# A change to a kernel

A Trainium2 kernel in raw Bass. Each change is traced through the code before it is run; then its result is given, and at the end why.

## The inputs

From the reference program:

~~~python
D_MODEL = 1024
BATCH = 1
SEQ = 1024
DEPTH = 1
DEC_BATCH = 8
DEC_SEQ = 1
PAST_LEN = 8192
PAGE_SIZE = 128
D_MIX = D_MODEL
ATTN_WIDTH = D_MIX // 2
S5_WIDTH = D_MIX - ATTN_WIDTH
HEAD_DIM = 64
V_DIM = 2 * HEAD_DIM
N_HEADS = ATTN_WIDTH // V_DIM
ROT_DIM = HEAD_DIM // 4
ROPE_THETA = 500000.0
Q_BLOCK = 128
S5_GROUP = 16
S5_GROUPS = S5_WIDTH // S5_GROUP
S5_STATE = 64
N_GROUPS_MOE = 4
EXP_PER_GROUP = 8
N_EXPERTS = N_GROUPS_MOE * EXP_PER_GROUP
TOP_K_IN_GROUP = 2
D_EXPERT = D_MODEL // 4
PROJ_COLS = 2 * N_HEADS * HEAD_DIM * 2 + N_HEADS * V_DIM + S5_WIDTH
EPS = 1e-5
NEG_INF = -1e30
kernel_name = "hymba_diffattn_s5_hmoe_step"
~~~

The reference program's inputs, by name, type and shape:

~~~text
x_prompt: float32 [1, 1024, 1024]
x_sample: float32 [8, 1, 1024]
cache_k: float32 [1, 640, 128, 8, 64]
cache_v: float32 [1, 640, 128, 4, 128]
state_s5_re: float32 [1, 8, 32, 64]
state_s5_im: float32 [1, 8, 32, 64]
page_table: int32 [8, 64]
ln1_g: float32 [1, 1024]
w_in: float32 [1, 1024, 2048]
lambda_q1: float32 [1, 64]
lambda_k1: float32 [1, 64]
lambda_q2: float32 [1, 64]
lambda_k2: float32 [1, 64]
subln_g: float32 [1, 128]
s5_a_re: float32 [1, 32, 64]
s5_a_im: float32 [1, 32, 64]
s5_log_dt: float32 [1, 32]
s5_b_re: float32 [1, 32, 64, 16]
s5_b_im: float32 [1, 32, 64, 16]
s5_c_re: float32 [1, 32, 16, 64]
s5_c_im: float32 [1, 32, 16, 64]
s5_d: float32 [1, 512]
w_glu: float32 [1, 512, 512]
b_glu: float32 [1, 512]
w_out: float32 [1, 1024, 1024]
ln2_g: float32 [1, 1024]
w_router_group: float32 [1, 1024, 4]
b_router_group: float32 [1, 4]
w_router_expert: float32 [1, 4, 1024, 8]
b_router_expert: float32 [1, 4, 8]
w_gate: float32 [1, 32, 1024, 256]
w_up: float32 [1, 32, 1024, 256]
w_down: float32 [1, 32, 256, 1024]
ln_f_g: float32 [1024]
~~~

## The kernel

This version passes the check below. Parts that the changes do not touch are left out, as marked.

~~~python
import numpy as np
import concourse.bass as bass
from concourse import mybir
from contextlib import ExitStack
SEQ, NB, D = 1024, 8, 1024
TT = SEQ + NB
KD = D // 128
NT = SEQ // 128
H, HD, VD = 4, 64, 128
QKW = 2 * H * HD
PROJ = 4 * QKW
NPAGE, PG = 64, 128
# ... lines 13 to 16 left out
SPP = 4
# ... lines 18 to 22 left out
NQ = 4
# ... lines 24 to 27 left out
NE, EG, NG = 32, 8, 4
DE = D // 4
CAP = 96
ROWS = CAP + NB
MORE = (SEQ - 1) // CAP
MAXT = 56
# ... lines 34 to 37 left out
GELU_C = float(np.sqrt(2.0 / np.pi))
C_ID, C_ONE, C_UP, C_MASK = 0, 128, 256, 384
C_SUM = 512
C_NEG = 640
# ... lines 42 to 48 stand in the diff
QP = 4
PARTS = GRP // QP
def psum_keys(unit):
    k, a = unit[0], unit[1:]
    first = len(a) > 1 and a[-1] == 0
    return {
# ... lines 55 to 62 left out
        "ot": [(("oT",) + a, 1)],
        "pt": [(("PT",) + a + (n,), 1) for n in range(4)] + [(("PTn",) + a, 1)],
        "bP": [(("pt",) + a, 2)], "bK": [(("kk",) + a, 2)], "bX": [(("X",) + a, 1)], "bY": [(("Y",) + a, 2)],
# ... lines 66 to 73 stand in the diff
    for x in range(NPASS):
        for t in range(TURNS):
            for g in range(2):
# ... lines 77 to 115 left out
    S, C, T, O = [], [], [], []
# ... lines 117 to 146 left out
    for i in range(NT):
        x = [(("ld3",), 9.0), (("glu", 4, 0), 2.5), (("ot", NT - 1), 1.0)]
        late += [(("out", i, a, f), half, x) for a in range(2) for f in range(2)]
        fin += [(("hn", i), 0.0, [(("out", i, 1, 1), 1.2)]), (("hs", i), 0.0, [(("hn", i), 2.8)]),
                (("hT", i), 1.0, [(("hs", i), 1.0)]), (("r", i), 0.7, [(("hT", i), 1.7)])]
# ... lines 152 to 158 stand in the diff
    k, w = unit[0], 0.128 * (unit[1] + 1) if len(unit) > 1 else 0
    return {"S": 3.0 + 3.0 * w, "T": 0.5 + 0.8 * w, "O": 0.5, "pt": 1.3, "bY": 5.0, "bP": 1.5, "bK": 1.6,
            "bX": 0.8, "q": 0.8, "k": 0.8, "v": 0.8, "hT": 1.5, "out": 1.0}.get(k, 1.0)
def make_plan():
    lists = streams()
    at = {k: 0 for k in lists}
# ... lines 165 to 176 left out
    while True:
        heads = []
        for rank, k in enumerate(lists):
# ... lines 180 to 190 left out
        ready, rank, k = min(soon, key=lambda x: x[1]) if soon else min(heads)
# ... lines 192 to 224 left out
def hymba_step(nc, io):
    f32, i32, u32 = mybir.dt.float32, mybir.dt.int32, mybir.dt.uint32
    ALU, ACT, AX = mybir.AluOpType, mybir.ActivationFunctionType, mybir.AxisListType.X
    MUL, ADD, SUB, MAX, MIN = ALU.mult, ALU.add, ALU.subtract, ALU.max, ALU.min
# ... lines 229 to 241 left out
    with ctx:
        def sb(name, shape, dt=f32):
            return ctx.enter_context(nc.sbuf_tensor(name, shape, dt))
        def sem(name):
            return ctx.enter_context(nc.semaphore(name))
        consts = sb("consts", [128, C_END])
        ident, ones = consts[:, C_ID:C_ID + 128], consts[:, C_ONE:C_ONE + 128]
# ... lines 249 to 255 stand in the diff
        ring = sb("ring", [128, RING, 512])
        dv = sb("dv", [NB, QKW])
        qpad = sb("qpad", [128, H, NB, 32])
        knT = sb("knT", [128, H, NB])
# ... lines 260 to 273 left out
        def region(base, size, pat=None, /, **kw):
            v = arena[:, base:base + size]
            return v if pat is None else v.rearrange(pat, **kw)
# ... lines 277 to 324 left out
        wout = region(9216, KD * D, "p (k n) -> p k n", k=KD)
        h2 = region(17408, 2048, "p (s n) -> p s n", s=2)
        h2T = region(19456, 2048, "p (s k n) -> p s k n", s=2, k=KD)
        wr = sb("wr", [128, KD, 36])
# ... lines 329 to 337 stand in the diff
        R = [region(b, NT * CAP, "p (t n) -> p t n", t=NT) for b in (21504, 22272)]
        TO = [region(b, NT * MAXT, "p (t n) -> p t n", t=NT) for b in (23040, 23488)]
        OH = [region(24384 + 256 * c, 256, "p (t e) -> p t e", t=NT) for c in range(2)]
        OHs = region(24896, 288, "p (t e) -> p t e", t=NT + 1)
        xmf, ringf = xm[:, :, :].rearrange("p k n -> p (k n)"), ring[:, :, :].rearrange("p a n -> p (a n)")
# ... lines 343 to 350 stand in the diff
        yg = [[w[:, 2048 * s + 1024 * c:2048 * s + 1024 * c + 1024] for c in range(2)]
              for w in (WX[2], WX[0], WX[3]) for s in range(3)]
# ... lines 353 to 355 left out
        WA = ctx.enter_context(nc.psum_tensor("WA", [128, 512 * BANKS], f32))
        W = [WA[:, 1024 * i:1024 * i + 1024] for i in range(3)]
# ... lines 358 to 388 left out
        s_hst = [sem(f"s_hst{n}") for n in range(2)]
        s_fx = sem("s_fx")
        s_rexp, s_rex2, s_oh, s_lst, s_route = (sem(x) for x in ("s_rexp", "s_rex2", "s_oh", "s_lst", "s_route"))
        m_w = [sem(f"m_w{n}") for n in range(4)]
        m_hg = [sem(f"m_hg{n}") for n in range(2)]
        m_st = [sem(f"m_st{n}") for n in range(2)]
        m_sd = [sem(f"m_sd{n}") for n in range(2)]
        m_T, m_hT, m_gu, m_th, m_he, m_heT, m_heS, m_y, m_ys = (sem(x) for x in (
# ... lines 397 to 402 left out
        def slot(*key):
            p, n = SPOT[key][0:2]
            return WA[:, 512 * p:512 * p + 512 * n]
        def filled(*key):
            return ps_full[SPOT[key][0]], SPOT[key][2]
        def full_sem(*key):
            return ps_full[SPOT[key][0]]
        def free_sem(*key):
            return ps_free[SPOT[key][0]]
        def vacant(eng, *key):
            for p, count in SPOT[key][3]:
                eng.wait_ge(ps_free[p], count)
# ... lines 415 to 420 left out
        def _(sp):
            sp.dma_start(ptab[:, :], io["page_table"]).then_inc(s_tab, 16)
            for k in range(KD):
                sp.dma_start(xm[:, k, :], io["xT"][k, :, :]).then_inc(s_xk[k], 16)
            for k in range(KD):
                sp.dma_start(w_q[:, k, :], io["w_in"][0, k, :, :]).then_inc(s_wq, 16)
            for k in range(KD):
                sp.dma_start(w_u[:, k, :], io["w_in"][3, k, :, :]).then_inc(s_wk[k], 16)
            sp.wait_ge(s_tab, 16)
            page_regs = [ctx.enter_context(sp.register(f"page{j}")) for j in range(GRP)]
            def eight(cache, first, unit, half):
                sp.load(page_regs, ptab[0:1, bass.ds(first, GRP)])
                pages = [sp.snap(x, min_val=0, max_val=POOL - 1) for x in page_regs]
                for n, j in enumerate((0, 2, 4, 6, 1, 3, 5, 7)):
                    if n % QP == 0:
                        sp.wait_ge(s_pgfree, unit * PARTS + (n // QP + 1))
# ... lines 437 to 449 left out
            def weights(e, v):
                sp.dma_start(Wgu[v], io["w_gu"][e, :, :, :].rearrange("a p k n -> p (a k) n")).then_inc(m_w[v], 16)
                sp.dma_start(Wdn[v], io["w_dn"][e, :, :, :].rearrange("a p k n -> p (a k) n")).then_inc(m_w[v], 16)
            sp.wait_ge(s_route, 1)
            weights(slice(0, 1), 0)
            sp.wait_ge(s_pgfree, RING // QP + NB * 2 * NPAGE // QP)
            weights(slice(1, 2), 1)
            sp.wait_ge(*filled("o", NT))
# ... lines 458 to 460 left out
            with sp.Fori(1, n4) as q:
                for v in range(4):
                    e = sp.value_load(plan_t[0:1, bass.ds(4 * q + v, 1)], min_val=0, max_val=NE - 1)
                    sp.wait_ge(m_y, 4 * q + (v - 3))
                    weights(bass.ds(e, 1), v)
            sp.wait_ge(s_stored, 1)
            for i in range(NT):
                for c in range(2):
                    sp.dma_start(yg[i][c], io["y_scratch"][SEQ * c + 128 * i:SEQ * c + 128 * i + 128, :]).then_inc(f_g[i], 16)
            for i in range(NT + 1):
                sp.wait_ge(f_out, i + 1)
                if i < NT:
                    sp.dma_start(io["y_p"][i, :, :], x1[:, i, :]).then_inc(f_st, 16)
                else:
                    sp.dma_start(io["y_s"], x1[0:NB, NT, :]).then_inc(f_st, 16)
            sp.wait_ge(f_st, 16 * (NT + 1))
        @block.gpsimd
        def _(gp):
            gp.dma_start(consts[:, :], io["consts"]).then_inc(s_cst, 16)
            gp.dma_start(colw[:, :], io["colw"]).then_inc(s_cst, 16)
            gp.dma_start(rope[:, :, :], io["rope"]).then_inc(s_cst, 16)
            def stats():
                gp.memset(qpad[:, :, :, :], 0.0).then_inc(s_qbd, 1)
# ... lines 484 to 491 left out
            def root(x, key):
                gp.wait_ge(s_ms, POW[key] + 1)
                gp.tensor_tensor(x, x, consts[0:x.shape[0], C_NH:C_NH + 1].to_broadcast(list(x.shape)), ALU.pow).then_inc(s_rs, 1)
# ... lines 495 to 497 left out
            def dout():
# ... lines 499 to 528 left out
            def bU(n):
# ... lines 530 to 535 left out
                src = io["u_scratch"][n, :, :, :].rearrange("(g h) s c -> h g s c", h=W5)
                smp = io["us_scratch"][n, :, :].rearrange("(g h) b -> h g b", h=W5)
                for s in range(CH):
                    r = 16 * (CH - 1 - s)
                    gp.dma_start(U[r:r + 16, :, NB:NB + NC], src[:, :, s, :]).then_inc(s_u5, 16)
# ... lines 541 to 559 left out
            def bS(n):
                gp.wait_ge(s_y5, 2 * n + 2)
                dst = io["y5_scratch"][n, :, :, :].rearrange("(g h) s c -> h g s c", h=W5)
                for s in range(CH):
                    gp.dma_start(dst[:, :, s, :], tq[16 * s:16 * s + 16, :, NB:NB + NC]).then_inc(s_yst, 16)
                gp.dma_start(io["ys_scratch"][n, :, :].rearrange("(g h) b -> h g b", h=W5), tq[0:16, :, 0:NB])\
                    .then_inc(s_yst, 16)
            def ld1():
                gp.wait_ge(s_yst, 16 * (CH + 1) * NQ)
                for n in range(NQ):
                    gp.dma_start(yT[:, n, 0:SEQ], io["y5_scratch"][n, :, :, :].rearrange("p s c -> p (s c)"))\
                        .then_inc(s_wl, 16)
                    gp.dma_start(yT[:, n, SEQ:TT], io["ys_scratch"][n, :, :]).then_inc(s_wl, 16)
# ... lines 573 to 584 left out
                gp.dma_start(x1[0:NB, NT, :], io["x_s"]).then_inc(s_x1, 16)
            def hn(i):
                root(st[:, 28 + i % 2:29 + i % 2], ("hn", i))
# ... lines 588 to 603 stand in the diff
                gp.memset(hg[0], 0.0)
                gp.drain()
                gp.wait_ge(s_route, 1)
                for n in range(2):
                    gp.wait_ge(s_hst[n], 16 * (NT // 2))
# ... lines 609 to 615 stand in the diff
            gp.wait_ge(s_pgfree, RING // QP + NB * 2 * NPAGE // QP)
            gp.memset(hg[1], 0.0)
            gp.drain()
# ... lines 619 to 621 left out
            for v in range(2, 4):
                gp.wait_ge(m_T, v - 1)
                gather(0, v)
# ... lines 625 to 635 stand in the diff
                                      bass.IndirectOffsetOnAxis(ap=rows[0:NB, c:c + 1], axis=0)).then_inc(f_g[NT], 16)
            def inv_rms(i):
                gp.wait_ge(f_ms, i + 1)
                x = st[:, i:i + 1]
                gp.tensor_tensor(x, x, consts[:, C_NH:C_NH + 1], ALU.pow).then_inc(f_rs, 1)
# ... lines 641 to 643 left out
            gp.wait_ge(s_fx, 32 * NQ)
            for n in range(2):
                gp.wait_ge(s_ust[n], 32)
                gp.wait_ge(s_hst[n], 16 * (NT // 2))
# ... lines 648 to 650 left out
        def _(act):
# ... lines 652 to 657 left out
            def dq():
# ... lines 659 to 661 left out
                act.drain().then_inc(free_sem("dp"), 1)
                act.drain().then_inc(s_dq, 1)
            def dprep():
                act.wait_ge(*filled("rep"))
                act.activation(rep, slot("rep")[:, :], ACT.Copy).then_inc(s_rep, 1)
                act.drain().then_inc(free_sem("rep"), 1)
                act.wait_ge(s_lam, 1)
                act.activation(lamt[:, 2:4], lamt[:, 0:2], ACT.Exp).then_inc(s_lam, 1)
            def dkv():
# ... lines 671 to 673 left out
                act.drain().then_inc(free_sem("dkv"), 1)
                act.drain().then_inc(s_dq, 1)
            def k(i, f):
# ... lines 677 to 686 left out
                act.activation(kbuf[i % 2], slot("k", i)[:, :], ACT.Copy, scale=rstd[:, i:i + 1]).then_inc(s_k, 1)
                act.drain().then_inc(free_sem("k", i), 1)
            def kt(i):
# ... lines 690 to 694 left out
                act.drain().then_inc(free_sem("kT", i), 1)
            def v(i, f):
# ... lines 697 to 699 left out
                act.activation(V[:, i, :], slot("v", i)[:, 0:QKW], ACT.Copy,
                               scale=rstd[:, i:i + 1]).then_inc(s_v, 1)
                act.drain().then_inc(free_sem("v", i), 1)
            def q(i, f):
# ... lines 704 to 711 left out
                act.activation(kbuf[i % 2], slot("q", i)[:, :], ACT.Copy, scale=rstd[:, i:i + 1]).then_inc(s_q, 1)
                act.drain().then_inc(free_sem("q", i), 1)
            def qt(i):
# ... lines 715 to 718 left out
                act.drain().then_inc(free_sem("qT", i), 1)
            def S(i, h):
# ... lines 721 to 725 left out
                for c in range(2):
# ... lines 727 to 730 left out
                    act.drain().then_inc(free_sem("S", i, h, c), 1)
                    act.drain().then_inc(s_exp, 1)
            def T(i, h):
# ... lines 734 to 736 left out
                act.drain().then_inc(free_sem("AT", i, h), 1)
            def ot(i):
# ... lines 739 to 742 left out
                act.drain().then_inc(free_sem("oT", i), 1)
# ... lines 744 to 759 left out
            def pt(x):
                for n in range(4):
                    act.wait_ge(*filled("PT", x, n))
                    act.activation(sall[:, n, :], slot("PT", x, n)[:, :], ACT.Copy)
                    act.drain().then_inc(free_sem("PT", x, n), 1)
                act.wait_ge(*filled("PTn", x))
                act.activation(ptn[:, :], slot("PTn", x)[0:NB, 0:128], ACT.Copy)
                act.drain().then_inc(free_sem("PTn", x), 1)
                act.drain().then_inc(s_ptw, 1)
            def s5a():
# ... lines 770 to 774 left out
                act.activation(r8, sm5[:, 1, :], ACT.Exp, scale=float(CH)).then_inc(s_act5, 1)
            def bP(n):
                act.wait_ge(*filled("pt", n))
                act.activation(PT5.rearrange("p m j q -> p (m j q)"), slot("pt", n)[:, :], ACT.Copy).then_inc(s_pt5, 1)
                act.drain().then_inc(free_sem("pt", n), 1)
            def bK(n):
# ... lines 781 to 786 left out
                act.drain().then_inc(free_sem("kk", n), 1)
            def bX(n, j):
# ... lines 789 to 791 left out
                act.drain().then_inc(free_sem("X", n, j), 1)
            def bY(n, y):
                act.wait_ge(*filled("Y", n, y))
                act.activation(ytile(y), ypsum(n, y), ACT.Square, scale=float(np.sqrt(0.044715))).then_inc(s_sqy, 1)
            def bG(n, y):
                act.wait_ge(s_gx, 2 * n + y + 1)
                act.activation(ytile(y), ytile(y), ACT.Tanh, scale=GELU_C).then_inc(s_g5, 1)
            def glu(n, a):
# ... lines 800 to 810 left out
                act.drain().then_inc(free_sem("z", n, a), 1)
                act.drain().then_inc(s_zt, 1)
            def hn(i):
                r = 128 if i < NT else NB
                act.wait_ge(s_xo, i + 1)
                if i >= 2:
                    act.wait_ge(s_hst[i % 2], 16 * (i // 2))
                    act.wait_ge(*filled("hT", i - 2))
                act.activation(h2[0:r, i % 2, :], x1[0:r, i, :], ACT.Square,
                               accum_out=st[0:r, 28 + i % 2:29 + i % 2]).then_inc(s_sq2, 1)
            def pick2():
# ... lines 822 to 832 left out
            def tanh(q, v):
                act.wait_ge(m_gu, 4 * q + (v + 1))
                act.activation(tg[v % 2][0:ROWS, :], W[2][0:ROWS, 512 * (v % 2):512 * (v % 2) + 256], ACT.Tanh, scale=0.5)\
                    .then_inc(m_th, 1)
            def turned(q, v):
                act.wait_ge(m_heT, 4 * q + (v + 1))
                act.activation(heT_[v % 2].rearrange("p (k n) -> p k n", k=2)[:, :, 0:ROWS],
                               (SC, OD)[v % 2][:, 0:256].rearrange("p (k n) -> p k n", k=2)[:, :, 0:ROWS], ACT.Copy, scale=0.5).then_inc(m_heS, 1)
# ... lines 841 to 873 left out
        def _(dve):
# ... lines 875 to 938 left out
            def dprep():
                dve.wait_ge(s_qbd, 1)
                dve.wait_ge(*filled("dqt"))
                src = slot("dqt")[:, 0:H * NB].rearrange("p (h x y) -> p h x y", h=H, y=SPP)
# ... lines 943 to 1079 left out
            def dout():
# ... lines 1081 to 1085 left out
                dve.drain().then_inc(free_sem("dss"), 1)
            def dout2():
# ... lines 1088 to 1091 left out
                dve.tensor_tensor(aD2[:, :, :], slot("drep")[:, 0:H * NB].rearrange("p (h b) -> p h b", h=H), aD[:, :, :], MUL)
                dve.drain().then_inc(free_sem("drep"), 1)
# ... lines 1094 to 1265 left out
            def bG(n, y):
                dve.wait_ge(s_g5, 2 * n + y + 1)
                dve.scalar_tensor_tensor(ytile(y), ytile(y), 1.0, ypsum(n, y), ADD, MUL).then_inc(s_y5, 1)
                dve.drain().then_inc(free_sem("Y", n, y), 1)
# ... lines 1270 to 1284 left out
            def out_(i, a=1, f=1):
# ... lines 1286 to 1288 left out
                if i < NT:
# ... lines 1290 to 1292 left out
                    dve.drain().then_inc(free_sem("o", i, a), 1)
                else:
# ... lines 1295 to 1298 left out
                    dve.drain().then_inc(free_sem("o", i), 1)
# ... lines 1300 to 1305 left out
            def hs(i):
                r = 128 if i < NT else NB
                root_wait(("hn", i))
                dve.tensor_scalar(h2[0:r, i % 2, :], x1[0:r, i, :], st[0:r, 28 + i % 2:29 + i % 2], None, MUL)
                dve.drain().then_inc(s_h2, 1)
            def hT(i):
                r = 128 if i < NT else NB
# ... lines 1313 to 1319 stand in the diff
                    dve.tensor_copy(last[1], last[0])
                    return
                if i >= 2:
                    dve.wait_ge(*filled("r", i - 2))
                dve.tensor_tensor(h2T[:, i % 2, :, 0:r], slot("hT", i)[:, :].rearrange("p (k n) -> p k n", k=KD)[:, :, 0:r],
                                  colw[:, KD:2 * KD].unsqueeze(2).to_broadcast([128, KD, r]), MUL)
                dve.drain().then_inc(free_sem("hT", i), 1)
                dve.drain().then_inc(s_h2T, 1)
            def r_(i):
# ... lines 1329 to 1331 left out
                dve.drain().then_inc(free_sem("r", i), 1)
            used = [27648]
            def small(*shape):
                n = int(np.prod(shape))
                v = region(used[0], n)
                used[0] += n
                return v if len(shape) == 1 else v.rearrange("p (a b) -> p a b", a=shape[0])
# ... lines 1339 to 1345 stand in the diff
            el, v8, hot1, hot2 = (small(T9, EG) for _ in range(4))
            def wide(x, n, t=T9):
                return x.unsqueeze(2).to_broadcast([128, t, n])
# ... lines 1349 to 1397 left out
            def pick1():
                dve.wait_ge(s_fx, 32 * NQ)
                pick_a(0, NT)
            def pick2():
                dve.memset(OHs[:, NT, :], 0.0)
                pick_b(0, NT)
                dve.drain()
                dve.tensor_tensor(OHs[:, 0:NT, :], OH[0], OH[1], ADD)
                dve.drain().then_inc(s_oh, 1)
                pick_w(0, NT)
                dve.memset(zero, 0.0)
                dve.tensor_tensor(iota, row(C_TI, MAXT, 1)[:, 0, :], consts[:, C_TOK:C_TOK + 1].to_broadcast([128, MAXT]), ADD)
# ... lines 1410 to 1413 left out
            def pick_rows():
# ... lines 1415 to 1421 left out
                dve.drain().then_inc(s_lst, 1)
# ... lines 1423 to 1426 left out
            def ranked(c, last_r):
                rank = slot("rank")[:, 0:256].rearrange("p (t e) -> p t e", t=NT)
# ... lines 1429 to 1451 left out
            def rt0():
                dve.wait_ge(*filled("rank"))
# ... lines 1454 to 1467 left out
                dve.drain().then_inc(s_lst, 1)
            def rt1():
                ranked(1, None)
                dve.drain().then_inc(s_lst, 1)
                dve.drain().then_inc(free_sem("rank"), 1)
            def lists():
# ... lines 1474 to 1492 left out
                dve.wait_ge(*filled("ids"))
                got, e52, d52 = slot("ids")[0:CAP, 0:MAXT], big[0:CAP, 0:MAXT], big[0:CAP, 64:64 + MAXT]
                dve.scalar_tensor_tensor(e52, got, 0.0, iota[0:CAP, :], EQ, MUL)
                dve.drain()
                dve.scalar_tensor_tensor(d52, got, -1.0, e52, ADD, ADD)
                dve.drain()
# ... lines 1499 to 1529 stand in the diff
            for n in range(2):
                dve.wait_ge(s_hst[n], 16 * (NT // 2))
            n3 = dve.value_load(plan_t[0:1, MAXT + 1:MAXT + 2], min_val=NE // 4 - 1, max_val=MAXT // 4 - 1)
            scale(0, 1)
# ... lines 1534 to 1580 left out
        def _(pe):
            def mm(out, lhsT, rhs, first=True, last=True, **kw):
                return pe.matmul(out, lhsT, rhs, start=first, stop=last, **kw)
            def stats():
                pe.nop().then_inc(s_pgfree, RING // QP)
# ... lines 1586 to 1593 left out
                pe.nop().then_inc(full_sem("ss"), 1)
            def dq():
# ... lines 1596 to 1602 left out
                last.then_inc(full_sem("dp"), 1)
# ... lines 1604 to 1609 left out
            def dprep():
# ... lines 1611 to 1614 left out
                last.then_inc(full_sem("dqt"), 1)
# ... lines 1616 to 1619 left out
                last.then_inc(full_sem("rep"), 1)
            def dkv():
# ... lines 1622 to 1626 left out
                last.then_inc(full_sem("dkv"), 1)
            def dk2():
                pe.wait_ge(s_drope, 2)
                vacant(pe, "dkt")
                for j in range(2 * H):
                    src = qk[0:NB, QKW + 128 * j:QKW + 128 * j + 128] if j < H else du[:, 128 * (j - H):128 * (j - H) + 128]
                    last = pe.transpose(slot("dkt")[:, NB * j:NB * j + NB], src, ident[0:NB, 0:NB])
                last.then_inc(full_sem("dkt"), 1)
            def u(n, a, f):
# ... lines 1636 to 1642 left out
                if f == 1:
                    last.then_inc(full_sem("u", n, a), 1)
            def product(key, w, i, f):
# ... lines 1646 to 1649 left out
                if f == 1:
                    last.then_inc(full_sem(key, i), 1)
# ... lines 1652 to 1657 left out
            def kt(i):
# ... lines 1659 to 1662 left out
                last.then_inc(full_sem("kT", i), 1)
            def qt(i):
# ... lines 1665 to 1668 left out
                last.then_inc(full_sem("qT", i), 1)
            def S(i, h):
# ... lines 1671 to 1673 left out
                for c in range(2):
# ... lines 1675 to 1679 left out
                    last.then_inc(full_sem("S", i, h, c), 1)
            def T(i, h):
# ... lines 1682 to 1687 left out
                last.then_inc(full_sem("AT", i, h), 1)
            def O(i, h):
# ... lines 1690 to 1696 left out
                last.then_inc(full_sem("O", i, h), 1)
            def ot(i):
# ... lines 1699 to 1702 left out
                last.then_inc(full_sem("oT", i), 1)
            def landed(x, unit, half, p):
                pe.wait_ge(s_pg[PARTS * half + p], 16 * QP * (SPP * UPB * x + unit // 2 + 1))
            def K(x, t, g, y, p):
# ... lines 1707 to 1724 left out
                pe.nop().then_inc(s_pgfree, 1)
# ... lines 1726 to 1733 left out
            def m2(x):
                pe.wait_ge(s_m1, x + 1)
                pe.transpose(mxT, mrow[:, 0:1], ident).then_inc(s_mT, 1)
            def m3(x):
                pe.wait_ge(s_mrep, x + 1)
                mm(mbP, mrep[:, :, :].rearrange("a j e -> a (j e)"), ones[0:1, 0:1]).then_inc(s_mb, 1)
            def pt(x):
                pe.wait_ge(s_pexp, x + 1)
                for n in range(4):
# ... lines 1743 to 1746 left out
                    last.then_inc(full_sem("PT", x, n), 1)
                    if n == 0:
                        pe.wait_ge(s_l, 2 * x + 1)
                        mm(lP, consts[:, C_SUM:C_SUM + 128], mrow[:, 2:3]).then_inc(s_lP, 1)
                vacant(pe, "PTn", x)
                pe.transpose(slot("PTn", x)[0:NB, 0:128], snew[:, :], ident).then_inc(full_sem("PTn", x), 1)
            def Vv(x, y, r, g, p):
# ... lines 1754 to 1769 left out
                if r == TURNS - 1 and g == 1 and p == PARTS - 1:
                    mm(acc[0:32, :], ptn[:, 0:32], dv[:, :], False, True, skip_group_check=True).then_inc(s_pv, 1)
# ... lines 1772 to 1776 left out
            def dout():
                pe.wait_ge(s_ad2, 1)
                vacant(pe, "dss")
                mm(slot("dss")[0:32, 0:1], aD2[:, :, :].rearrange("p h b -> p (h b)"), ones[:, 0:1])\
                    .then_inc(full_sem("dss"), 1)
            def dout2():
                pe.wait_ge(s_ad2, 2)
                vacant(pe, "drep")
                mm(slot("drep")[:, 0:H * NB], ones[0:32, :], dg32).then_inc(full_sem("drep"), 1)
            def bP(n):
# ... lines 1787 to 1792 left out
                last.then_inc(full_sem("pt", n), 1)
            def bK(n):
# ... lines 1795 to 1803 left out
                last.then_inc(full_sem("kk", n), 1)
            def bX(n, j):
# ... lines 1806 to 1813 left out
                last.then_inc(full_sem("X", n, j), 1)
            def bY(n, y):
# ... lines 1816 to 1831 left out
                last.then_inc(full_sem("Y", n, y), 1)
            def glu(n, a):
                pe.wait_ge(s_wl, 16 * (2 * NQ + 1))
# ... lines 1835 to 1844 left out
                last.then_inc(full_sem("z", n, a), 1)
            def out_(i, a=0, f=0):
# ... lines 1847 to 1850 left out
                if i == NT:
# ... lines 1852 to 1857 left out
                    last.then_inc(full_sem("o", i), 1)
# ... lines 1859 to 1864 left out
                if f == 1:
                    last.then_inc(full_sem("o", i, a), 1)
            def hT(i):
                r = 128 if i < NT else NB
# ... lines 1869 to 1874 stand in the diff
            def r_(i):
                r = 128 if i < NT else NB
# ... lines 1877 to 1883 stand in the diff
                pe.wait_ge(s_oh, 1)
                vacant(pe, "rank")
                rank = slot("rank")[:, 0:288]
                mm(rank, consts[:, C_UP:C_UP + 128], OHs.rearrange("p t e -> p (t e)"), True, False,
# ... lines 1888 to 1892 left out
                last.then_inc(full_sem("rank"), 1)
            def ids_():
                pe.wait_ge(s_lst, 2)
                vacant(pe, "ids")
                for c in range(2):
                    for i in range(NT):
# ... lines 1899 to 1917 stand in the diff
                        pe.wait_ge(ps_free[p], USES[p])
# ... lines 1919 to 1925 stand in the diff
            def gate_up(q, v):
                pe.wait_ge(m_w[v % 4], 32 * q + 32 * (v // 4 + 1))
                pe.wait_ge(m_hT, 4 * q + (v + 1))
# ... lines 1929 to 1931 left out
                last.then_inc(m_gu, 1)
# ... lines 1933 to 1938 left out
            def down(q, v, first=False):
# ... lines 1940 to 1942 left out
                for a in range(2):
                    for k in range(2):
                        last = mm(W[1][0:ROWS, 512 * a:512 * a + 512], heT_[v % 2][:, 128 * k:128 * k + ROWS],
                                  Wdn[v % 4][:, k, 512 * a:512 * a + 512], k == 0, k == 1)
                last.then_inc(m_y, 1)
            def step(q, v, first=False, last=False):
# ... lines 1949 to 1956 stand in the diff
            pe.wait_ge(s_route, 1)
            n3 = pe.value_load(plan_t[0:1, MAXT + 1:MAXT + 2], min_val=NE // 4 - 1, max_val=MAXT // 4 - 1)
            pe.wait_ge(s_h2T, NT + 1)
# ... lines 1960 to 1966 stand in the diff
                for v in range(4):
                    step(q, v)
            for v in range(4):
                step(n3, v, last=True)
def constants():
# ... lines 1972 to 1984 left out
    c[:, C_I8:C_I8 + 8] = np.arange(8)
    c[:, C_I32:C_I32 + 32] = np.arange(32)
    c[:, C_THR:C_THR + MORE + 1] = float(CAP) * np.arange(MORE + 1)
    c[:, C_VAL:C_VAL + 9] = (p[:, None] + 128 * np.arange(9)) < TT
# ... lines 1989 to 1994 stand in the diff
    pos[NT] = NPAGE * PG
    ang = (pos[..., None] * inv).astype(np.float32)
    rope = np.concatenate([np.cos(ang), np.sin(ang)], -1).astype(np.float32).transpose(1, 0, 2)
    return c, np.ascontiguousarray(rope)
def pairs(a):
    a = a.reshape(NQ, 2, JQ, P5, *a.shape[2:])
    return a.transpose(1, 3, 0, 2, *range(4, a.ndim)).reshape(128, NP5, *a.shape[4:])
def layout(x):
# ... lines 2003 to 2012 stand in the diff
    ddiag[:, np.arange(W5), :, np.arange(W5)] = x["s5_d"][0].reshape(G5, W5).T[:, None, :]
    return {
        "consts": consts, "rope": rope, "colw": colw, "lamv": lam,
        "s5_par": np.stack([pairs(x["s5_a_re"][0]), pairs(x["s5_a_im"][0]),
# ... lines 2017 to 2021 left out
        "ddiag": ddiag.reshape(128, G5, W5), "w_glu": x["w_glu"][0].reshape(4, 128, QKW).transpose(1, 0, 2),
        "b_glu": x["b_glu"][0].reshape(4, 128).T, "w_out": x["w_out"][0].reshape(KD, 128, D).transpose(1, 0, 2),
        "w_r": np.concatenate([x["w_router_group"][0],
# ... lines 2025 to 2031 stand in the diff
        "xT": xall.T.reshape(KD, 128, TT), "w_in": w_in.reshape(KD, 128, 4, QKW).transpose(2, 0, 1, 3),
        "cacheK": x["cache_k"][0].reshape(POOL, PG, H, 2, HD).transpose(0, 3, 4, 2, 1).reshape(POOL, 128, H * PG),
# ... lines 2034 to 2040 stand in the diff
}
def kernel(**inputs):
    from concourse import bacc
# ... lines 2044 to 2046 left out
    io = {k[3:]: nc.dram_tensor(k, v.shape, mybir.dt.from_np(v.dtype), kind="ExternalInput").ap()
          for k, v in arrays.items()}
    for k, shape in OUTS.items():
        io[k] = nc.dram_tensor(f"out_{k}", shape, mybir.dt.float32, kind="ExternalOutput").ap()
    for k, shape in SCRATCH.items():
        io[k] = nc.dram_tensor(k, shape, mybir.dt.float32, kind="Internal").ap()
# ... lines 2053 to 2062 left out
~~~

## The check

Each version is built for the chip and then run in the instruction-level simulator with its race detector on. The run must end, and the outputs must be finite and agree with the reference within bounds. A version can fail by a data race, a semaphore race, a deadlock, NaN or inf, wrong values, a read of memory that it has not written, or a refusal by the build. The simulator fills memory that was never written with NaN and refuses most reads of bytes that still belong to an earlier tile. The race detector takes semaphore waits and drains, with what follows from them, as order. Queue order serves between TensorE's matmuls and transposes, except in the row-tile case below; on another engine it does not order a compute instruction's write after an earlier compute instruction's read, whatever the distance. It also counts as data races, when nothing orders them, two engines on one PSUM bank and 32-partition quadrant, reads included; two matmuls from different row tiles of one tiling mode into one bank and quadrant; and two Pool instructions in which different Q7 cores both read or both write the same 16 partitions, the cores being counted from each operand's start partition. A wait on an engine's compute instruction covers its earlier compute instructions. Most reads of SBUF or PSUM bytes last written under another tensor's name are refused, padding included.

## Change 1, to the kernel above

~~~diff
--- before.py
+++ after.py
@@ -42,7 +42,8 @@
 C_M0, C_M1 = 656, 672
 C_I8, C_I32, C_THR, C_TOK, C_VAL, C_TI = 688, 696, 728, 739, 748, 757
 C_NH = C_TI + 128
-C_END = C_NH + 1
+C_Q = C_NH + 1
+C_END = C_Q + 1
 BANKS = 6
 HALVES = ("u", "k", "v", "q", "out")
 PAGE_US, PAGE_LAG, PACE = 6.0, 3.6, 7.1
@@ -66,8 +67,7 @@
         "glu": [(("z",) + a, 1)],
         "out": [(("o",) + a[:2], 1)] if first or a == (NT,) else [],
         "hT": [(("hT",) + a, 2)], "r": [(("r",) + a, 1)],
-        "dout": [(("dss",), 1)], "dout2": [(("drep",), 1)], "rank": [(("rank",), 1)], "ids": [(("ids",), 1)],
-        "turn0": [(("t0",), 2)],
+        "dout": [(("dss",), 1)], "dout2": [(("drep",), 1)], "rank": [(("rank",), 1)], "ids": [(("ids",), 1)], "spread": [(("sp",), 1)],
     }.get(k, [])
 def streams():
     dec = [(("dprep",), 2.5, [(("dq",), 6.0)])]
@@ -152,7 +152,8 @@
     fin += [(("pick1",), 0.0, [(("r", NT - 1), 0.5)]), (("pick2",), 0.0, [(("pick1",), 5.0)]),
             (("rank",), 3.1, [(("pick2",), 5.0)]), (("rt0",), 0.0, [(("rank",), 0.5)]), (("rt1",), 0.0, [(("rt0",), 9.0)]),
             (("ids",), 5.5, [(("rt1",), 7.5)]), (("lists",), 0.0, [(("ids",), 0.5)]),
-            (("turn0",), 1.7, [(("lists",), 14.0), (("out", NT), 0.0)])]
+            (("spread",), 0.5, [(("lists",), 3.5)]), (("route",), 0.0, [(("spread",), 0.5)]),
+            (("turn0",), 0.0, [(("route",), 14.0), (("out", NT), 0.0)])]
     return {"dec": dec, "C": C, "O": O, "T": T, "S": S, "qt": qt, "fin": fin, "s5": s5, "proj": proj, "q": qs,
             "late": late}
 def hold(unit):
@@ -249,7 +250,7 @@
         causal = consts[:, C_MASK:C_MASK + 128]
         rope = sb("rope", [128, NT + 1, 2 * NROT])
         ptab = sb("ptab", [1, NB * NPAGE], i32)
-        colw = sb("colw", [128, 3 * KD])
+        colw = sb("colw", [128, 4 * KD])
         lamt = sb("lamt", [128, 8])
         rstd = sb("rstd", [128, NT + 1])
         xm = sb("xm", [128, KD, TT])
@@ -329,9 +330,8 @@
         br = sb("br", [128, 36])
         logit = sb("logit", [128, NT + 1, 36])
         bglu = sb("bglu", [128, 4])
-        ids = sb("ids", [128, MAXT], u32)
         dst = sb("dst", [128, MAXT], u32)
-        idc = sb("idc", [128, 8], u32)
+        idc = sb("idc", [128, 16], u32)
         rows = sb("rows", [NB, 2], u32)
         wts = sb("wts", [128, 2, NT + 1])
         plan_t = sb("plan_t", [1, MAXT + 2], i32)
@@ -343,8 +343,10 @@
         WX = [region(21504, 6144), ringf[:, 0:6144], region(9216, 6144), xmf[:, 0:6144]]
         Wgu = [w[:, 0:4096].rearrange("p (k n) -> p k n", k=KD) for w in WX]
         Wdn = [w[:, 4096:6144].rearrange("p (k n) -> p k n", k=2) for w in WX]
-        hg = [qpad[:, :, :, :].rearrange("p h b n -> p (h b n)"), ringf[:, 6144:7168]]
+        qpf = qpad[:, :, :, :].rearrange("p h b n -> p (h b n)")
+        hg, ids = [qpf[:, 0:768], ringf[:, 6144:6912]], qpf[:, 768:768 + 3 * MAXT]
         hgT = [x.rearrange("p (k n) -> p k n", k=KD) for x in (region(28280, 1024), xmf[:, 6144:7168])]
+        big = region(25184, 288)
         yb = [region(15360 + 1024 * s, 1024) for s in range(2)]
         tg, he, heT_ = ([region(17408 + 512 * a + 256 * s, 256) for s in range(2)] for a in range(3))
         lnf = region(19456, D)
@@ -588,16 +590,17 @@
             def hs(i):
                 if i < NT:
                     gp.wait_ge(s_h2, i + 1)
-                    gp.dma_start(io["h2_scratch"][128 * i:128 * i + 128, :], h2[:, i % 2, :]).then_inc(s_hst[i % 2], 16)
+                    gp.dma_start(io["h2_scratch"][512 * i:512 * i + 512, :].rearrange("(p q) d -> p (q d)", q=4), h2[:, i % 2, :]).then_inc(s_hst[i % 2], 16)
             def gather(q, v):
-                gp.indirect_dma_start(hg[v % 2][0:CAP, :], None, io["h2_scratch"],
-                                      bass.IndirectOffsetOnAxis(ap=idc[0:CAP, v:v + 1], axis=0),
-                                      bounds_check=SEQ - 1, oob_is_err=False)\
-                    .then_inc(m_hg[v % 2], 16)
+                for b in range(3):
+                    gp.indirect_dma_start(hg[v % 2][:, 256 * b:256 * b + 256], None, io["h2_scratch"],
+                                          bass.IndirectOffsetOnAxis(ap=idc[:, 3 * v + b:3 * v + b + 1], axis=0),
+                                          bounds_check=4 * SEQ - 1, oob_is_err=False)\
+                        .then_inc(m_hg[v % 2], 16)
             def scatter(q, v):
                 gp.wait_ge(m_ys, 4 * q + (v + 1))
                 gp.dma_start(io["y_dec"][bass.ds(4 * NB * q + NB * v, NB), :], yb[v % 2][CAP:ROWS, :]).then_inc(m_sd[v % 2], 16)
-                gp.indirect_dma_start(io["y_scratch"], bass.IndirectOffsetOnAxis(ap=idc[0:CAP, 4 + v:5 + v], axis=0),
+                gp.indirect_dma_start(io["y_scratch"], bass.IndirectOffsetOnAxis(ap=idc[0:CAP, 12 + v:13 + v], axis=0),
                                       yb[v % 2][0:CAP, :], None, bounds_check=2 * SEQ - 1, oob_is_err=False).then_inc(m_st[v % 2], 16)
             def lists():
                 gp.wait_ge(s_pgfree, RING // QP + (3 * SPP * NPAGE + GRP) // QP)
@@ -609,7 +612,7 @@
                 gather(0, 0)
             todo = {"stats": stats, "dprep": dprep, "dkv": dkv, "dk2": dk2, "u": u, "k": k, "v": v, "O": O, "dout": dout,
                     "bU": bU, "bK": bK, "bH": bH, "bS": bS, "ld1": ld1, "ld2": ld2, "ld3": ld3, "hn": hn, "hs": hs,
-                    "lists": lists}
+                    "route": lists}
             for unit in PLAN:
                 if unit[0] in todo:
                     todo[unit[0]](*unit[1:])
@@ -625,11 +628,12 @@
             n3 = gp.value_load(plan_t[0:1, MAXT + 1:MAXT + 2], min_val=NE // 4 - 1, max_val=MAXT // 4 - 1)
             with gp.Fori(0, n3) as q:
                 for v in range(4):
+                    gp.wait_ge(m_T, 4 * q + (v + 3))
                     scatter(q, v)
                     gather(q + 1, v)
             for v in range(4):
                 scatter(n3, v)
-            gp.wait_ge(s_lst, 3)
+            gp.wait_ge(s_lst, 4)
             gp.wait_ge(s_stored, 1)
             for c in range(2):
                 gp.indirect_dma_start(yg[NT][c][0:NB, :], None, io["y_dec"][0:NE * NB, :],
@@ -1313,7 +1317,10 @@
                 dve.wait_ge(*filled("hT", i))
                 if i == NT:
                     last = [x[:, :, CAP:ROWS] for x in hgT]
-                    dve.tensor_tensor(last[0], slot("hT", i)[:, :].rearrange("p (k n) -> p k n", k=KD)[:, :, 0:r],
+                    dve.wait_ge(*filled("r", NT - 1))
+                    dve.tensor_tensor(last[0], slot("hT", i)[:, :].rearrange("p (k n) -> p k n", k=KD)[:, :, 64:64 + r],
+                                      colw[:, 3 * KD:4 * KD].unsqueeze(2).to_broadcast([128, KD, r]), MUL)
+                    dve.tensor_tensor(h2T[:, 1, :, 0:r], slot("hT", i)[:, :].rearrange("p (k n) -> p k n", k=KD)[:, :, 0:r],
                                       colw[:, KD:2 * KD].unsqueeze(2).to_broadcast([128, KD, r]), MUL)
                     dve.drain().then_inc(free_sem("hT", i), 1)
                     dve.drain().then_inc(s_h2T, 1)
@@ -1339,7 +1346,7 @@
             T9, EQ = NT + 1, ALU.is_equal
             ex = rtf[:, 0:5 * T9].rearrange("p (t n) -> p t n", t=T9)
             over, incl, B, zero = (rtf[:, 64 + 32 * a:96 + 32 * a] for a in range(4))
-            big, cmp_, iota = region(25184, 288), region(25472, (MAXT - NE) * NE), region(23936, MAXT)
+            cmp_, iota = region(25472, (MAXT - NE) * NE), region(23936, MAXT)
             big8, OH8 = region(28056, 32), [region(28088 + 32 * c, 32) for c in range(2)]
             f9, gtop, gsum, t1, t2 = (small(T9) for _ in range(5))
             v4, ghot = small(T9, NG), small(T9, NG)
@@ -1499,31 +1506,42 @@
                 dve.tensor_scalar(e52, d52, float(SEQ), -float(SEQ), ALU.is_ge, MUL)
                 dve.tensor_copy(dst[0:CAP, :], d52)
                 dve.drain()
-                dve.tensor_tensor(ids[0:CAP, :], e52, d52, ADD)
+                dve.tensor_tensor(big[0:CAP, 128:128 + MAXT], e52, d52, ADD)
+                dve.drain().then_inc(s_lst, 1)
                 dve.drain().then_inc(free_sem("ids"), 1)
-                dve.tensor_copy(idc[0:CAP, 0:4], ids[0:CAP, 0:4])
+            def route():
+                dve.wait_ge(*filled("sp"))
+                dve.scalar_tensor_tensor(ids.rearrange("p (n b) -> p b n", b=3),
+                                         slot("sp")[:, 0:3 * MAXT].rearrange("p (b n) -> p b n", b=3), 4.0,
+                                         consts[:, C_Q:C_Q + 1].unsqueeze(2).to_broadcast([128, 3, MAXT]), MUL, ADD)
+                dve.drain().then_inc(free_sem("sp"), 1)
+                dve.tensor_copy(idc[:, 0:12], ids[:, 0:12])
                 dve.drain().then_inc(s_route, 1)
-            def scale(q, v, src=None):
-                dve.wait_ge(m_T, 4 * q + (v + 1))
-                dve.tensor_tensor(hgT[v % 2][:, :, 0:CAP], (W[0] if src is None else src)[:, :]
-                                  .rearrange("p (k n) -> p k n", k=KD)[:, :, 0:CAP],
-                                  colw[:, KD:2 * KD].unsqueeze(2).to_broadcast([128, KD, CAP]), MUL).then_inc(m_hT, 1)
+            def scale(q, v):
+                rows_ = hgT[v % 2][:, :, 0:CAP]
+                dve.wait_ge(m_hg[v % 2], 96 * q + 48 * (v // 2 + 1))
+                if v >= 2:
+                    dve.wait_ge(m_gu, 4 * q + (v - 1))
+                dve.transpose(rows_.rearrange("p k (b j) -> p k b j", b=3),
+                              hg[v % 2].rearrange("p (b k j) -> p k b j", b=3, k=KD)).then_inc(m_T, 1)
+                dve.drain()
+                dve.tensor_tensor(rows_, rows_, colw[:, 3 * KD:4 * KD].unsqueeze(2).to_broadcast([128, KD, CAP]), MUL)\
+                    .then_inc(m_hT, 1)
             def turn0():
-                scale(0, 0, slot("t0"))
-                dve.drain().then_inc(free_sem("t0"), 1)
+                scale(0, 0)
             todo = {"stats": stats, "dq": dq, "dprep": dprep, "dkv": dkv, "dk2": dk2, "u": u, "k": k, "q": q, "S": S, "C": C, "O": O, "AN": AN,
                     "m1": m1, "m2": m2, "m3": m3, "pt": pt, "V": Vv, "ov": ov, "dout": dout, "dout2": dout2, "s5a": s5a, "bA": bA, "bK": bK,
                     "bE": bE, "bH": bH, "bY": bY, "bG": bG, "glu": glu, "out": out_, "hn": hn, "hs": hs, "hT": hT,
-                    "r": r_, "pick1": pick1, "pick2": pick2, "rt0": rt0, "rt1": rt1, "lists": lists, "turn0": turn0}
+                    "r": r_, "pick1": pick1, "pick2": pick2, "rt0": rt0, "rt1": rt1, "lists": lists, "route": route, "turn0": turn0}
             for unit in DVE_PLAN:
                 if unit[0] in todo:
                     todo[unit[0]](*unit[1:])
             def silu(q, v, more=True):
                 gu, out = W[2][0:ROWS, 512 * (v % 2):512 * (v % 2) + 512], he[v % 2][0:ROWS, :]
                 if more:
-                    dve.tensor_copy(idc[0:CAP, v:v + 1], ids[0:CAP, bass.ds(4 * q + (v + 4), 1)])
+                    dve.tensor_copy(idc[:, 3 * v:3 * v + 3], ids[:, bass.ds(12 * q + (3 * v + 12), 3)])
                 dve.wait_ge(m_th, 4 * q + (v + 1))
-                dve.tensor_copy(idc[0:CAP, 4 + v:5 + v], dst[0:CAP, bass.ds(4 * q + v, 1)])
+                dve.tensor_copy(idc[0:CAP, 12 + v:13 + v], dst[0:CAP, bass.ds(4 * q + v, 1)])
                 dve.scalar_tensor_tensor(out, tg[v % 2][0:ROWS, :], 1.0, gu[:, 0:DE], ADD, MUL)
                 dve.drain()
                 dve.tensor_tensor(out, out, gu[:, DE:], MUL).then_inc(m_he, 1)
@@ -1869,6 +1887,10 @@
                 pe.wait_ge(s_h2, i + 1)
                 vacant(pe, "hT", i)
                 for k in range(KD):
+                    if i == NT:
+                        for b in range(4):
+                            mm(slot("hT", i)[32 * b:32 * b + 32, 128 * k + 64:128 * k + 64 + r],
+                               h2[0:r, i % 2, 256 * b + 32 * k:256 * b + 32 * k + 32], ident[0:r, 0:r])
                     last = pe.transpose(slot("hT", i)[:, 128 * k:128 * k + r], h2[0:r, i % 2, 128 * k:128 * k + 128],
                                         ident[0:r, 0:r])
                 last.then_inc(full_sem("hT", i), 1)
@@ -1877,7 +1899,7 @@
                 pe.wait_ge(s_h2T, i + 1)
                 vacant(pe, "r", i)
                 for k in range(KD):
-                    x = h2T[:, i % 2, k, :] if i < NT else hgT[0][:, k, CAP:ROWS]
+                    x = h2T[:, i % 2, k, :] if i < NT else h2T[:, 1, k, 0:NB]
                     last = mm(slot("r", i)[0:r, 0:36], x, wr[:, k, :], k == 0, k == KD - 1)
                 last.then_inc(full_sem("r", i), 1)
             def rank_():
@@ -1899,19 +1921,13 @@
                         last = mm(slot("ids")[0:CAP, 0:MAXT], R[c][:, i, :], TO[c][:, i, :], c + i == 0,
                                   c == 1 and i == NT - 1)
                 last.then_inc(full_sem("ids"), 1)
-            def turn(q, v, out=None):
-                pe.wait_ge(m_hg[v % 2], 32 * q + 16 * (v // 2 + 1))
-                if out is None:
-                    pe.wait_ge(m_hT, 4 * q + v)
-                for k in range(KD):
-                    last = pe.transpose((W[0] if out is None else out)[:, 128 * k:128 * k + CAP],
-                                        hg[v % 2][0:CAP, 128 * k:128 * k + 128], ident[0:CAP, 0:CAP])
-                last.then_inc(m_T, 1)
-            def turn0():
-                vacant(pe, "t0")
-                turn(0, 0, slot("t0"))
-                pe.wait_ge(m_T, 1)
-                pe.nop().then_inc(full_sem("t0"), 1)
+            def spread():
+                pe.wait_ge(s_lst, 3)
+                vacant(pe, "sp")
+                for b in range(3):
+                    last = mm(slot("sp")[:, MAXT * b:MAXT * b + MAXT],
+                              consts[32 * b:32 * b + 32, C_SUM:C_SUM + 128], big[32 * b:32 * b + 32, 128:128 + MAXT])
+                last.then_inc(full_sem("sp"), 1)
             def settled(*places):
                 for p in places:
                     if USES[p]:
@@ -1919,7 +1935,7 @@
             todo = {"stats": stats, "dq": dq, "dprep": dprep, "dkv": dkv, "dk2": dk2, "u": u, "k": k_, "kt": kt, "v": v, "q": q, "qt": qt,
                     "S": S, "T": T, "O": O, "ot": ot, "K": K, "m1": m1, "m2": m2, "m3": m3, "V": Vv, "pt": pt, "ov": ov,
                     "dout": dout, "dout2": dout2, "bP": bP, "bK": bK, "bX": bX, "bY": bY, "glu": glu, "out": out_, "hT": hT,
-                    "r": r_, "rank": rank_, "ids": ids_, "turn0": turn0}
+                    "r": r_, "rank": rank_, "ids": ids_, "spread": spread}
             for unit in PLAN:
                 if unit[0] in todo:
                     todo[unit[0]](*unit[1:])
@@ -1949,8 +1965,6 @@
                 turn_he(q, v)
                 if not (last and v == 3):
                     gate_up(q, v + 1)
-                if not (last and v >= 2):
-                    turn(q, v + 2)
                 if first and v == 0:
                     settled(2, 3)
                 down(q, v, first)
@@ -1960,7 +1974,6 @@
             settled(4)
             gate_up(0, 0)
             settled(0, 1, 5)
-            turn(0, 1)
             for v in range(4):
                 step(0, v, first=True)
             with pe.Fori(1, n3) as q:
@@ -1989,6 +2002,7 @@
     c[:, C_TOK:C_TOK + 9] = (p[:, None] + 128 * np.arange(9)) * c[:, C_VAL:C_VAL + 9]
     c[:, C_TI:C_TI + 128] = np.arange(128)
     c[:, C_NH] = -0.5
+    c[:, C_Q] = p // 32
     inv = np.float32(500000.0) ** (-np.arange(0, 16, 2, dtype=np.float32) / np.float32(16))
     pos = np.zeros((NT + 1, 128), np.float32)
     pos[:NT] = np.arange(SEQ).reshape(NT, 128)
@@ -2003,10 +2017,11 @@
     xp, xs = x["x_prompt"][0], x["x_sample"][:, 0]
     xall = np.concatenate([xp, xs], 0)
     w_in = x["w_in"][0].reshape(KD, 128, PROJ)
-    colw = np.zeros((128, 3 * KD), np.float32)
+    colw = np.zeros((128, 4 * KD), np.float32)
     colw[:, 0:KD] = x["ln1_g"][0].reshape(KD, 128).T
     colw[:, KD:2 * KD] = x["ln2_g"][0].reshape(KD, 128).T
     colw[:, 2 * KD] = x["subln_g"][0]
+    colw[:, 3 * KD:4 * KD] = x["ln2_g"][0].reshape(4, KD, 32).transpose(0, 2, 1).reshape(128, KD)
     lam = np.stack([x[f"lambda_{n}"][0] for n in ("q1", "k1", "q2", "k2")])
     consts, rope = constants()
     ddiag = np.zeros((CH, W5, G5, W5), np.float32)
@@ -2025,7 +2040,8 @@
                                x["w_router_expert"][0].transpose(1, 0, 2).reshape(D, NE)], 1)
         .reshape(KD, 128, 36).transpose(1, 0, 2),
         "b_r": np.concatenate([x["b_router_group"][0], x["b_router_expert"][0].reshape(NE)]),
-        "w_gu": np.concatenate([x["w_gate"][0], x["w_up"][0]], 2).reshape(NE, KD, 128, 2 * DE).transpose(0, 2, 1, 3),
+        "w_gu": np.concatenate([x["w_gate"][0], x["w_up"][0]], 2)
+        .reshape(NE, 4, KD, 32, 2 * DE).transpose(0, 1, 3, 2, 4).reshape(NE, 128, KD, 2 * DE),
         "w_dn": x["w_down"][0].reshape(NE, 2, 128, D).transpose(0, 2, 1, 3), "ln_f_g": x["ln_f_g"],
         "x_p": x["x_prompt"].reshape(NT, 128, D), "x_s": x["x_sample"].reshape(NB, D),
         "page_table": x["page_table"].reshape(1, NB * NPAGE).astype(np.int32),
@@ -2034,7 +2050,7 @@
         "cacheV": x["cache_v"][0].reshape(POOL, PG, H * VD),
     }
 SCRATCH = {"u_scratch": (NQ, 128, CH, NC), "us_scratch": (NQ, 128, NB), "y5_scratch": (NQ, 128, CH, NC),
-           "ys_scratch": (NQ, 128, NB), "h2_scratch": (SEQ, D), "y_scratch": (2 * SEQ, D), "y_dec": (MAXT * NB, D)}
+           "ys_scratch": (NQ, 128, NB), "h2_scratch": (4 * SEQ, D // 4), "y_scratch": (2 * SEQ, D), "y_dec": (MAXT * NB, D)}
 OUTS = {
     "y_p": (NT, 128, D), "y_s": (NB, D), "k_p": (NT, 128, QKW), "v_p": (NT, 128, QKW),
     "h_p": (2, 128, NP5), "k_s": (NB, QKW), "v_s": (NB, QKW), "h_s": (2, 128, NP5, NB),
~~~

### Trace

1. Hunks in order.
- `C_Q` adds one constant column.
- `psum_keys` drops `turn0` (`t0`, 2 banks) and adds `spread` (`sp`, 1 bank).
- The plan adds `spread` and `route` between `lists` and `turn0`.
- `colw` grows to 32 columns.
- `ids` becomes an fp32 view of `qpad` columns 768 to 935. `idc` grows to 16 columns, `hg` becomes 768 wide, and `big` is defined earlier.
- The gp store of h2 goes to a [4096, 256] scratch. `gather` becomes three indirect DMAs, scatter indices move to `idc` 12 to 15, a `m_T` wait is added, and `s_lst` 3 becomes 4.
- DVE `hT` for NT writes two layouts. `lists` ends with a `big` write, `route` is new, and `scale` now does a 32x32 transpose.
- `silu` refreshes three index columns.
- PE `hT` for NT adds four 32-column matmuls per k, `r` reads h2T, `turn` is removed and `spread` is added.
- The host side permutes `w_gu` and `ln2_g`.

2. Feature order. After the gather, partition 32Q+j, block b holds 256 features of quarter Q of token 32b+j. `dve.transpose` on 32x32 blocks puts feature 256Q+32k+i of token 32b+j at partition 32Q+i, chunk k, column 32b+j. `w_gu` is reshaped `(NE, 4, KD, 32, ...)` and transposed to (4, 32, KD), so partition 32Q+i, chunk k is the same feature. The fourth part of `colw` has the same order. These agree.

3. Shapes. `hg[v % 2].rearrange("p (b k j) -> p k b j", b=3, k=KD)` has 3·8·32 = 768 elements. The output `rows_` has 8 chunks of 96 = 3·32. Both start at partition 0, and both lie in SBUF as fp32. No operand rule is broken.

4. Indices. For a valid row, `route` gives 4·token + p//32 in fp32, and `tensor_copy` casts that into u32 `idc`. A row is 256 elements wide, and row 4t+Q holds quarter Q of token t. The store view `"(p q) d -> p (q d)"` on rows 512i to 512i+511 places exactly that. An empty row, carrying SEQ or more, gives at least 4096, above the bound 4095, so it is skipped. The gp memset of `hg[0]` covers columns 0 to 767 only, so it leaves `ids` intact.

5. Gather semaphores. Each gather adds 48. Turn (0,0) waits 48, (0,2) waits 96, (1,0) waits 96+48 = 144, and (q,3) waits 96q+96. Gather (0,2) follows `m_T` ≥ 1, so the three DMAs of two turns never share a semaphore in flight. Gather (1,0) waits `m_T` ≥ 3, the transpose of (0,2), which is the last reader of `hg[0]`. Gather (q+1,3) waits 4q+6, which is the transpose of (q+1,1), the last reader of `hg[1]`. The counts hold.

6. Does the added `m_T` wait deadlock? Before scatter (0,0), gp needs the transpose of (0,2). That needs `m_hg[0]` ≥ 96 from gather (0,2), issued before the loop, and `m_gu` ≥ 1, from gate_up(0,0). Neither needs a scatter. For (q,1), gp waits 4q+4, the transpose of (q,3), whose gather was issued in the previous trip. The placing of `scale` in the DVE loop is left out, so no finding rests there.

7. hgT reuse. `scale(q, v)` with v ≥ 2 waits `m_gu` 4q+v-1, which is gate_up(q, v-2), the last reader of `hgT[v % 2]`. For v of 0 or 1 there is no such wait. Whether `scale` is called so in a later q lies in the DVE loop, which is left out.

8. The NT decode tile. The four matmuls per k take `h2[0:r, ...]` at partition 0, so all sit in row tile 0, and write partitions 32b to 32b+31, columns 128k+64 to 128k+71. The following transpose writes columns 128k to 128k+7, also from row tile 0. Each starts its own group, and nothing accumulates, so cleared bits do no harm. Row tile 0 alone is used, and queue order serves. DVE reads the two parts after `filled`. The write of `h2T[:, 1, ...]` waits `filled("r", NT - 1)`, and tile 7 is the last reader of slot 1. PE `r` reads it after `s_h2T`. This closes.

9. `s_lst`. `ids_` waits 2, the new increment in `lists` gives 3, and `spread` waits 3. The final gp wait went from 3 to 4, matching one added increment. `pick_rows` also increments, from an unseen place. `big[0:CAP, 128:184]` is written for 96 partitions, and `spread` reads partitions 0 to 95 of it: all written.

10. `spread` itself. Its loop is `for b in range(3)` with `consts[32 * b:32 * b + 32, C_SUM:C_SUM + 128]` as stationary and `big[32 * b:32 * b + 32, 128:128 + MAXT]` as moving.
- b=0: K = 32 on partitions 0 to 31, row tile 0, output all 128 partitions, columns 0 to 55.
- b=1: partitions 32 to 63, row tile 32, columns 56 to 111.
- b=2: partitions 64 to 95, row tile 64, columns 112 to 167.

How many banks do they use? `"spread": [(("sp",), 1)]` gives one bank, and 168 fp32 columns are 672 bytes of its 2048. So three matmuls of one tiling mode (32 rows, 128 columns) and of three row tiles write the same bank in all four quadrants.

11. Does anything order them? Between the three `mm` calls there is no wait, drain or semaphore; only `last.then_inc(full_sem("sp"), 1)` follows the third. The Trainium skill's page on PSUM says different row tiles may not access one bank at once and that software must keep them apart; it measured error 1004 with four or more fp32 columns per matmul. Here there are 56. The tensor engine page has matmuls in distinct row groups run concurrently, starting about 4 ns apart. The check takes queue order between TensorE's matmuls and transposes, except between different row tiles of one tiling mode that write one bank and quadrant. Disjoint columns do not help. This is a bank conflict on every schedule.

12. A second place: `route` writes `ids` into `qpad` from DVE. Formerly only the gp memset reused `qpad` here, after its `s_pgfree` wait. `route` waits only `filled("sp")`, while PE reads `qpad` in the decode score products. Whether an earlier DVE or PE wait covers the last of those reads lies in left-out lines, so this stays a possible second race of the same kind.

13. Build legality of `spread`: start partitions 0, 32 and 64 are legal row tile positions, both operands start together, and the output of 56 columns fits a bank. `route` reads PSUM as one input and SBUF as the other, which is allowed. No refusal is visible.

14. Weighing. Layout, index arithmetic and gather counts agree, so wrong values are unlikely to come first. The certain fault is in `spread`: row tiles 0, 32 and 64 writing one bank and its quadrants with nothing between them. It is met in the routing phase, before any expert turn. The forecast is a data race reported there, with the `ids` write over `qpad` as a lesser candidate of the same class.

Verdict before the run: it fails with a data race (chance of passing: 7 in 100).

### Result

The version failed with a data race.

~~~text
PsumBankConflict: PSUM bank conflict (core 0): PE WRITE(WA) and the earlier PE WRITE(WA) both use PSUM bank 3, partitions 0-31, and nothing orders them: the earlier instruction is PE instruction #4090 and engine PE is only synchronized with PE instructions through #4081. PSUM collision: two Tensor Engine matmuls from different row tiles (stationary operands at SBUF partitions 0 and 32, tiling mode 32x128) write the same PSUM bank quadrant (partitions 0-127 and 0-127) without ordering. The PE array runs different row tiles of one tiling mode concurrently; on trn2 this is NRT error 1004 (PSUM_COLLISION) at 4 or more fp32 columns per matmul and silently wrong sums at 1-2 columns.
Prior Instruction I-10520 :  PE Matmult wait:S[ps_free1]>=33 out=[dt.float32@WA_set+512:[[3072, 128], [1, 56]]] in=[dt.float32@arena_set+25312:[[29304, 32], [1, 56]], dt.float32@consts_set+512:[[887, 32], [1, 128]]] start_tensor_calc=True stop_tensor_calc=True tile_size=(32, 128) tile_position=(0, 0) 
Current Instruction I-10521 :  PE Matmult out=[dt.float32@WA_set+568:[[3072, 128], [1, 56]]] in=[dt.float32@arena_set+963040:[[29304, 32], [1, 56]], dt.float32@consts_set+28896:[[887, 32], [1, 128]]] start_tensor_calc=True stop_tensor_calc=True tile_size=(32, 128) tile_position=(32, 0) 
~~~

## Trying a fix

Steps 10 and 11 found it: I-10520 and I-10521 are the b=0 and b=1 products of `spread`, row tiles 0 and 32, columns 0 to 55 and 56 to 111 of bank 3. A drain before each product orders all three and keeps the one-bank entry.

~~~diff
--- before.py
+++ after.py
@@ -1926,4 +1926,5 @@
                 vacant(pe, "sp")
                 for b in range(3):
+                    pe.drain()
                     last = mm(slot("sp")[:, MAXT * b:MAXT * b + MAXT],
                               consts[32 * b:32 * b + 32, C_SUM:C_SUM + 128], big[32 * b:32 * b + 32, 128:128 + MAXT])
~~~

Each product now starts with TensorE idle, so no two row tiles use bank 3 together; the columns stay disjoint and no count changes. The `hT` products all use row tile 0. What remains is what the first fault hid: `route` writing `ids` into `qpad`, and the expert loop with its left-out placing of `scale`. The drain carries little risk; those later places hold most of it. Chance of passing: 66 in 100.

The patched version passed the check.

The run confirms that the drains separate the row tiles, and that neither the `ids` write nor the expert loop, whose `scale` calls stand in left-out lines, shows a fault in the simulator; the patched version was not run on a chip. The patch cures the fault and gives up the overlap of the three products. The drain before b=0 is not needed, since `vacant` already covers the bank's earlier use.

## Why change 1 failed

The deciding rule is in the check and on the Trainium skill's PSUM page: different row tiles of one tiling mode may not write one bank and quadrant unordered. Before the change no `spread` existed; the index list came from the `ids` product, whose operands span all partitions, and `turn` started every operand at partition 0. A chip would be harmed too: the page measured error 1004 at four or more fp32 columns per matmul.

The trace in hindsight. The trace reached the real cause, and steps 10 and 11 decided it.

Step 12 is false where it says "only the gp memset reused `qpad` here": the old `gather` also wrote `hg[0]`, which was all of `qpad`. Its suspected second race over `ids` did not appear: the patched version keeps `ids` in `qpf` and is clean in the simulator. Step 6 says that the gather of (q,3) was issued in the previous trip; for q = 0 that is not so, since `gather(0, v)` for v = 3 stands before the loop, and the conclusion is unchanged. The patched run also clears in the simulator the doubts of step 7 and of the end of step 6, which rested on left-out lines. Recounted, the gather totals 48, 96 and 144 and the bound 4095 hold.

To carry over. When a change issues matmuls from different row tiles of one tiling mode, such as operands that start at partitions 0, 32 and 64, check that their outputs do not share a PSUM bank and quadrant without a wait or a drain between them; disjoint columns do not separate them.
